# A change to a kernel

A Trainium2 kernel in raw Bass. Each change is traced through the code before it is run; then its result is given, and at the end why.

## The inputs

From the reference program:

~~~python
D_MODEL = 2048
BATCH = 1
SEQ = 256
DEPTH = 1
N_MEM = 256
NORM_EPS = 1e-6
SSD_WIDTH = D_MODEL // 2
SSD_HEAD_DIM = 64
SSD_HEADS = SSD_WIDTH // SSD_HEAD_DIM
SSD_GROUPS = 2
SSD_HEADS_PER_GROUP = SSD_HEADS // SSD_GROUPS
SSD_STATE = 128
SSD_CONV = 4
SSD_CHUNK = 128
SSD_CONV_DIM = SSD_WIDTH + 2 * SSD_GROUPS * SSD_STATE
SSD_IN = SSD_WIDTH + SSD_CONV_DIM + SSD_HEADS
RWKV_WIDTH = D_MODEL - SSD_WIDTH
RWKV_HEAD_DIM = 64
RWKV_HEADS = RWKV_WIDTH // RWKV_HEAD_DIM
RWKV_DECAY_RANK = 96
RWKV_AAA_RANK = 96
RWKV_GATE_RANK = 256
RWKV_IN = 3 * RWKV_WIDTH + RWKV_DECAY_RANK + RWKV_AAA_RANK + RWKV_GATE_RANK
RWKV_LN_EPS = 64e-5
MIX_WIDTH = SSD_WIDTH + RWKV_WIDTH
D_IN = SSD_IN + RWKV_IN
XATTN_HEADS = 4
XATTN_HEAD_DIM = D_MODEL // XATTN_HEADS
D_FF = 4 * D_MODEL
N_Q_HEADS = 16
N_KV_HEADS = 2
HEAD_DIM = 64
Q_PER_KV = N_Q_HEADS // N_KV_HEADS
WINDOW = 128
BLOCK = 128
ATTN_WIDTH = N_Q_HEADS * HEAD_DIM
KV_WIDTH = N_KV_HEADS * HEAD_DIM
SSM_GROUP = 16
def setup_inputs(seed=0):
    out = dict(first_inputs(seed))
    for name, value in second_inputs(seed + 1).items():
        if name != "x":
            out[name + "_2"] = value
    return out
def setup_inputs(seed=0):
    import zlib
    import numpy as np
    out = dict(_drawn_inputs(seed))
    spreads = {}
    factors = {'ssd_conv_b': 5.883,
     'ssd_norm_g': 4.377,
     'rwkv_w2': 6.392,
     'rwkv_a0': 3.647,
     'rwkv_k_k': 4.021,
     'rwkv_k_a': 2.707,
     'rwkv_ln_w': 7.649,
     'rwkv_ln_b': 8.0,
     'norm_x_g': 8.0,
     'norm_mem_g': 8.0,
     'norm_ffn_g': 2.973,
     'attn_norm_g_2': 6.805,
     'b_in_2': 4.392,
     'attn_sinks_2': 17.051,
     'ssm_a_re_2': 64.0,
     'ssm_a_im_2': 30.192,
     'ssm_log_dt_2': 37.48,
     'ssm_b_re_2': 41.376,
     'ssm_b_im_2': 46.216,
     'ssm_c_re_2': 42.456,
     'ssm_c_im_2': 42.584,
     'b_glu_2': 8.0,
     'ffn_norm_g_2': 3.642,
     'conv_b_2': 5.382,
     'final_norm_g_2': 7.755}
    for name, (base, spread) in spreads.items():
        noise = np.random.default_rng([zlib.crc32(name.encode()), seed]).standard_normal(out[name].shape)
        drawn = base * np.exp(spread * noise) if base else spread * noise
        out[name] = __import__('jax').numpy.asarray(drawn.astype(out[name].dtype))
    for name, factor in factors.items():
        out[name] = (out[name] * factor).astype(out[name].dtype)
    return out
~~~

## The kernel

This version passes the check below. Parts that the changes do not touch are left out, as marked.

~~~python
from contextlib import ExitStack
from dataclasses import dataclass
import numpy as np
import concourse.bass as bass
from concourse import mybir
F32 = mybir.dt.float32
F32R = mybir.dt.float32r
I32 = mybir.dt.int32
ACT = mybir.ActivationFunctionType
ALU = mybir.AluOpType
AX = mybir.AxisListType
P = 128
T = 256
# ... lines 14 to 23 left out
RING = 4
RW = 1024 // P
# ... lines 26 to 35 left out
Q = 128
NCH = T // Q
# ... lines 38 to 40 left out
XH, XD = 4, 512
# ... lines 42 to 53 left out
for _i, _n in enumerate(["ident", "upper", "upper_in", "lower", "ones", "half_ones", "blocks", "sel"]
                        + [f"lev{k}" for k in range(LEVEL, LEVELS - 1)] + ["dist", "dist_b"]
                        + ["back"] + [f"back{k}" for k in range(1, RW)]):
    CONST_COLS[_n] = _i * P
def constants():
    i, j = np.arange(P)[:, None], np.arange(P)[None, :]
    lev = [((i >> (k + 1)) == (j >> (k + 1))) & (((j >> k) & 1) == 1) & (((i >> k) & 1) == 0)
           for k in range(LEVEL, LEVELS - 1)]
    dist = (i + P - np.arange(2 * P)[None, :]).astype(np.float32)
# ... lines 63 to 69 stand in the diff
    def __init__(self):
        self.at, self.n = {}, 0
    def add(self, name, cols):
        self.at[name] = (self.n, cols)
        self.n += cols
# ... lines 75 to 124 left out
KINDS = {
    "rwkv": Kind(1, 1), "z": Kind(0, 0, 1), "conv": Kind(3, 1, 1), "acc": Kind(),
    "gained": Kind(0, 0, 1, 1, 1), "emit": Kind(), "sumsq": Kind(0, 0, 1, 1),
    "relu2": Kind(0, 1, 1, 1), "gate": Kind(2, 1, 1), "val": Kind(0, 1, 1, 1),
    "scaled": Kind(), "plain": Kind(), "tok": Kind(), "bias": Kind(0, 1), "sigmoid": Kind(0, 0, 1),
# ... lines 130 to 140 left out
class Stream:
    def __init__(self, nc, stack, dram):
        self.nc, self.dram = nc, dram
        def sb(name, shape, dt=F32):
            return stack.enter_context(nc.sbuf_tensor(name, shape, dt))
        def sem(name):
            return stack.enter_context(nc.semaphore(name))
# ... lines 148 to 156 left out
        self.eps = sb("eps", [P, 8])
# ... lines 158 to 161 left out
        self.acc = stack.enter_context(nc.psum_tensor("acc", [P, 4, 512], F32))
        self.work = stack.enter_context(nc.psum_tensor("work", [P, 4, 512], F32))
# ... lines 164 to 184 left out
    def const(self, name, n=P):
        return self.consts[:, CONST_COLS[name]:CONST_COLS[name] + n]
    def par(self, name, i=None, n=1):
        at, cols = PARAMS.at[name]
# ... lines 189 to 195 left out
    def ring(self, stack, tag, parts=True, raw=None):
        nc = self.nc
        def sb(name, shape, dt=F32):
            return stack.enter_context(nc.sbuf_tensor(name + tag, shape, dt))
# ... lines 200 to 240 left out
    def sp(self, eng, ph, skip=0):
# ... lines 242 to 247 left out
    def load(self, eng, ph, c, n):
        slot = (ph.base["c"] + n) % RING
        at_least(eng, self.s_lo, c + (ph.base["c"] - RING + 1))
        eng.dma_start(self.raw[:, slot, :], ph.w[c + ph.w0]).then_inc(self.s_raw[slot], 16)
    def prefetch(self, eng, ph, raw):
        eng.wait_ge(self.s_lo, ph.base["c"])
        for c in range(RING):
            slot = (ph.base["c"] + c) % RING
            eng.dma_start(raw[:, slot, :], ph.w[c + ph.w0]).then_inc(self.s_raw[slot], 16)
    def act(self, eng, phs, aside=None, emit=None, at=None, last=None, finish=True, beside=None, along=None):
        at = at or phs[-1]
        for ph in phs:
            def step(v, j, ph=ph, last=last):
# ... lines 261 to 273 left out
                if isinstance(v, int) and v == 1 and ph.sum_after:
                    eng.wait_ge(self.s_sum, ph.norm)
                    eng.activation(self.root[:], self.work[:, 3, 0:T], ACT.Sqrt, scale=1.0 / D,
                                   bias=self.eps[:, 0:1]).then_inc(self.s_root, 1)
                    if ph.double:
                        eng.wait_ge(self.s_mean, 1)
                        eng.activation(ph.double.root, ph.double.mean, ACT.Sqrt, scale=1.0 / D,
                                       bias=self.eps[:, 0:1]).then_inc(self.s_root2, 1)
# ... lines 282 to 289 left out
    def act_split(self, eng, ph, v, j, emit=None, squares=None):
# ... lines 291 to 297 left out
    def act_chunk(self, eng, ph, v, j, k):
        c0 = ph.base["c"]
        n = j * ph.nc + k
        slot = (c0 + n) % RING
        eng.wait_ge(self.s_raw[slot], (v - j) * ph.nc * (16 // RING) + 16 * ((c0 + n) // RING + 1))
        at_least(eng, self.s_used, (v - j) * ph.nc + (c0 + n - RING + 1))
        eng.activation(self.hi[:, slot, :], self.raw[:, slot, :], ACT.Copy).then_inc(self.s_hi, 1)
    def emitted(self, ph):
        return ph.after is not None and ph.after.kind == "emit"
    def emit_high(self, eng, ph, pv):
        if ph.src:
            ph.src(eng, pv)
        for i in (2 * pv, 2 * pv + 1):
            ins = eng.activation(ph.out[:, i, 0, :], tile(self.x, i), ACT.Copy, scale=self.par(ph.g, i))
# ... lines 312 to 320 left out
    def act_finish(self, eng, ph, v, s):
# ... lines 322 to 331 left out
        if kind == "gained":
            out = pair(ph.out, v, ph.t0)
            for t in range(2):
                ins = eng.activation(out[:, t, 0, :], tile(self.x, v * 2 + t), ACT.Copy,
                                     scale=self.gain(ph.g, v * 2 + t))
            ins.then_inc(self.s_ghigh, 1)
        if kind in ("gained", "sumsq"):
            for t in range(2 if ph.gsq else 0):
                eng.activation(self.tq2[:, t, :], tile(self.x, v * 2 + t), ACT.Square, scale=self.par(ph.gsq, v * 2 + t))
# ... lines 341 to 350 left out
        elif kind in ("sigmoid", "glu_gate"):
            for t in range(2):
                ins = eng.activation(tile(ph.out, v * 2 + (ph.t0 + t)), self.tb[:, s, t, 3:3 + T],
                                     ACT.Sigmoid, bias=self.par(ph.g, v * 2 + (ph.g0 + t)))
            ins.then_inc(done, 1)
    def dve(self, eng, phs, aside=None, at=None, emit=None, last=None, finish=True, beside=None, along=None):
# ... lines 357 to 385 left out
    def split_low(self, eng, ph, v, j, k):
        n = j * ph.nc + k
        slot = (ph.base["c"] + n) % RING
        eng.wait_ge(self.s_hi, (v - j) * ph.nc + (ph.base["c"] + n + 1))
        eng.tensor_tensor(self.lo[:, slot, :], self.raw[:, slot, :],
                          self.hi[:, slot, :].bitcast(F32), ALU.subtract).then_inc(self.s_lo, 1)
    def evacuate(self, eng, ph, v, s):
        k, b, kind = ph.k, ph.base, ph.kind
        got = self.acc[:, s, :].rearrange("p (t n) -> p t n", t=2)
# ... lines 395 to 399 left out
        def link(ins):
            steps[0] += 1
            ins.then_inc(self.s_link, 1)
            eng.wait_ge(self.s_link, v * k.links + (b["links"] + steps[0]))
        if kind in ("gained", "acc", "sumsq"):
# ... lines 405 to 417 left out
        if kind == "tok":
            at = bass.ds(v * UNIT, UNIT) if not isinstance(v, int) else slice(v * UNIT, (v + 1) * UNIT)
# ... lines 420 to 486 left out
        elif kind == "bias":
# ... lines 488 to 526 left out
    def pe(self, eng, phs, beside=None, along=None):
# ... lines 528 to 537 left out
    def unit(self, eng, ph, v, j, beside=None):
# ... lines 539 to 543 left out
        for k in range(ph.nc):
# ... lines 545 to 547 left out
            slot = (b["c"] + n) % RING
# ... lines 549 to 556 left out
            for t in range(2):
                out = self.acc[:, s, t * T:(t + 1) * T]
                for q in range(CK):
# ... lines 560 to 562 left out
                    if ph.kind == "tok":
                        cols = slice(q * UNIT, (q + 1) * UNIT)
                        toks = slice(t * P, (t + 1) * P)
                        eng.matmul(out, a[:, 0, toks], self.hi[:, slot, cols], start=opens, stop=False)
                        eng.matmul(out, a[:, 1, toks], self.hi[:, slot, cols], start=False, stop=False)
                        ins = eng.matmul(out, a[:, 0, toks], self.lo[:, slot, cols], start=False, stop=closes)
                    else:
                        cols = slice(q * UNIT + t * P, q * UNIT + (t + 1) * P)
                        eng.matmul(out, self.hi[:, slot, cols], a[:, 0, :], start=opens, stop=False)
                        eng.matmul(out, self.hi[:, slot, cols], a[:, 1, :], start=False, stop=False)
                        ins = eng.matmul(out, self.lo[:, slot, cols], a[:, 0, :], start=False, stop=closes)
# ... lines 574 to 576 left out
    def sum_squares(self, eng, ph):
        if self.emitted(ph):
# ... lines 579 to 582 left out
            for kt in range(KT):
                ins = eng.matmul(self.work[:, 3, 0:T], self.const("ones"), ph.after.squares[:, kt, :],
# ... lines 585 to 589 left out
        for t in range(2):
            ins = eng.matmul(self.work[:, 3, 0:T], self.const("ones"), self.sq[:, t, :],
                             start=t == 0, stop=t == 1)
        for t in range(2 if ph.double else 0):
            ins = eng.matmul(self.work[:, 3, T:2 * T], self.const("ones"), self.sq2[:, t, :],
# ... lines 595 to 608 left out
        self.eng, self.s, self.n = eng, s, 0
    def __call__(self, ins):
        self.n += 1
        ins.then_inc(self.s, 1)
        self.eng.wait_ge(self.s, self.n)
def over(ap, n):
# ... lines 615 to 620 stand in the diff
        (self.tw, self.dec, self.icl, self.sg, self.ig, self.cs, self.ex, self.kraw, self.scanned, self.ksq, self.nsum,
         self.nroot, self.ninv, self.nback, self.kkn, self.bon, self.bsum, self.ls, self.ps) = (sem(n) for n in (
             "tanh_ready", "decay_product", "iclr_product", "decays_ready", "iclr_ready", "sums_ready", "exps_ready",
             "kk_raw", "decays_summed", "kk_squared", "norm_sum", "norm_root", "norm_inverse", "norm_back", "kk_normed",
             "bonus_terms", "bonus_sum", "vector_link_m", "scalar_link_m"))
        self.decays = b["f2"][:].rearrange("p a q -> p (a q)")[:, 0:2048]
        self.vts = low[:].rearrange("p a n -> p (a n)")
        self.slot = lambda i: s.work[:, i // 2, (i % 2) * T:(i % 2 + 1) * T]
        self.link = None
    def step(self, ph, v):
        return v if ph is self.conv else self.conv.units + v if ph is self.z else -1
    def pe(self, eng, ph, v):
        n, s, u, low = self.step(ph, v), self.s, self.u, self.low
        if n == 2:
# ... lines 635 to 637 left out
            for j in range(RW):
                eng.matmul(self.slot(j), low[:, 0, j * P:(j + 1) * P], self.b["tanh"][:], start=True,
                           stop=True).then_inc(self.dec, 1)
        elif n == 3:
            for j in range(RW):
                eng.wait_ge(self.sg, j // 2 + 1)
                eng.matmul(self.slot(j), low[:, 1, j * P:(j + 1) * P], u[:, PA0, :], start=True,
                           stop=True).then_inc(self.icl, 1)
# ... lines 646 to 659 stand in the diff
            eng.wait_ge(self.bon, 1)
            eng.wait_ge(self.kkn, 1)
            for q in range(4):
                eng.matmul(s.work[:, q, :], s.const("half_ones"), self.vts[:, 512 * q:512 * q + 512], start=True,
                           stop=True).then_inc(self.bsum, 1)
    def act(self, eng, ph, v):
        n, s, u, b = self.step(ph, v), self.s, self.u, self.b
        f1, f2 = b["f1"], b["f2"]
        if n == 1:
            eng.wait_ge(s.s_evac, self.rw.base["evac"] + self.rw.units)
            eng.activation(b["tanh"][:], u[:, PW0, :], ACT.Tanh).then_inc(self.tw, 1)
        elif n == 2:
            for j in range(RW):
                eng.wait_ge(self.dec, 2 * (j // 2) + 2)
                ins = eng.activation(self.decays[:, j * T:(j + 1) * T], self.slot(j), ACT.Sigmoid, bias=s.par("w0", j))
                if j % 2 == 1:
                    ins.then_inc(self.sg, 1)
        elif n == 3:
            for j in range(RW):
                eng.wait_ge(self.icl, 2 * (j // 2) + 2)
                ins = eng.activation(b["bb"][:, j, :], self.slot(j), ACT.Sigmoid, bias=s.par("a0", j))
            ins.then_inc(self.ig, 1)
            eng.activation(u[:, PG0:PG0 + 2, :], u[:, PG0:PG0 + 2, :], ACT.Sigmoid)
        elif n == 4:
            eng.wait_ge(self.kraw, 1)
            eng.wait_ge(self.scanned, 1)
# ... lines 686 to 692 stand in the diff
            eng.wait_ge(self.ps, 1)
            eng.activation(f1[:], f1[:], ACT.Exp, scale=-E_HALF)
            eng.activation(b["sfac"][:], b["karg"][:], ACT.Exp, scale=-E_HALF).then_inc(self.ex, 1)
    def dve(self, eng, ph, v):
        n, s, u, b = self.step(ph, v), self.s, self.u, self.b
        f1, f2, kk, bb, mid, karg, nrm = (b[t] for t in ("f1", "f2", "kk", "bb", "mid", "karg", "nrm"))
        k = u[:, K0:K0 + RW, :].rearrange("p a t -> p (a t)")
        kkf, bbf = (t[:].rearrange("p a t -> p (a t)") for t in (kk, bb))
        chunks = lambda t: t.rearrange("p (a q) -> p a q", q=Q)
        if n == 1:
            self.link = Link(eng, self.ls)
            eng.wait_ge(s.s_evac, self.rw.base["evac"] + self.rw.units - 1)
            for j in range(RW):
                ins = eng.tensor_scalar(kk[:, j, :], u[:, K0 + j, :], s.par("k_k", j), None, ALU.mult)
            ins.then_inc(self.kraw, 1)
            eng.memset(f1[:, :, 0:1], 0.0)
        elif n == 3:
            for i in range(2 * RW):
                if i % 4 == 0:
                    eng.wait_ge(self.sg, i // 4 + 1)
                ins = eng.tensor_tensor_scan(f1[:, i, 1:Q + 1], s.const("ones"), self.decays[:, i * Q:(i + 1) * Q], 0.0,
                                             ALU.mult, ALU.add)
            ins.then_inc(self.scanned, 1)
        elif n == 5:
            eng.wait_ge(self.scanned, 1)
            f4 = f1[:].rearrange("p (j c) q -> p j c q", c=2)
            eng.tensor_tensor(karg[:], f4[:, :, 0, Q], f4[:, :, 0, Q // 2], ALU.subtract)
            self.link(eng.tensor_copy(mid[:], f1[:, :, Q // 2]))
            eng.tensor_tensor(f1[:], f1[:], spread(mid[:], Q + 1), ALU.subtract)
            eng.tensor_tensor(karg[:], karg[:], mid[:].rearrange("p (j c) -> p j c", c=2)[:, :, 1],
                              ALU.add).then_inc(self.cs, 1)
        elif n == 6:
            eng.wait_ge(self.nroot, 1)
            self.link(eng.tensor_scalar(nrm[:], nrm[:], 1e-12, None, ALU.max))
            eng.reciprocal(nrm[:], nrm[:]).then_inc(self.ninv, 1)
# ... lines 728 to 735 left out
                ins = eng.scalar_tensor_tensor(out=self.vts[:, j * T:(j + 1) * T], in0=u[:, R0 + j, :],
                                               scalar=s.par("r_k", j), in1=u[:, K0 + j, :],
                                               op0=ALU.mult, op1=ALU.mult)
            ins.then_inc(self.bon, 1)
# ... lines 740 to 746 stand in the diff
            eng.wait_ge(self.ex, 1)
            eng.wait_ge(self.bon, 1)
            eng.tensor_tensor(chunks(bbf), chunks(bbf), f2[:, :, 1:Q + 1], ALU.mult)
            eng.tensor_tensor(chunks(k), chunks(k), f2[:, :, 1:Q + 1], ALU.mult)
def rwkv_prepare(nc, dram, s, u, b, low, lw):
    with ExitStack() as st:
# ... lines 753 to 756 left out
        f1, kk, bb, kr, vt, bt, kt, xpk, zpk = (b[n] for n in ("f1", "kk", "bb", "kr", "vt", "bt", "kt", "xpk", "zpk"))
# ... lines 758 to 763 left out
        rows = lambda hh: slice(64 * hh, 64 * hh + 64)
        order = (1, 0)
        def blocks(eng, c, hh, store):
            bank = (s.work, s.acc)[c][:, 2 * hh:2 * hh + 2, :].rearrange("p b n -> p (b n)")
# ... lines 768 to 772 left out
        with nc.Block() as block:
# ... lines 774 to 781 left out
            def _(eng):
                for c in range(NCH):
                    for j in range(RW):
                        ins = eng.transpose(s.acc[:, 2 * c + j // 4, (j % 4) * P:(j % 4 + 1) * P],
                                            u[:, V0 + j, c * Q:(c + 1) * Q], s.const("ident"))
                ins.then_inc(vtr, 1)
                eng.wait_ge(hat, 1)
                for c in order:
# ... lines 790 to 793 left out
                    for j in range(RW):
                        for hh in range(2):
                            ins = eng.matmul((s.work, s.acc)[c][:, 2 * hh + j // 4, (j % 4) * P:(j % 4 + 1) * P],
                                             bb[rows(hh), j, c * Q:(c + 1) * Q], kr[rows(hh), j, c, 0, :],
# ... lines 798 to 801 left out
                for i, src in enumerate((bb, u[:, K0:K0 + RW, :])):
                    for j in range(RW):
                        ins = eng.transpose(s.work[:, 2 * i + j // 4, (j % 4) * P:(j % 4 + 1) * P],
                                            src[:, j, 0:Q], s.const("ident"))
                ins.then_inc(tts, 1)
            @block.scalar
            def _(eng):
                eng.wait_ge(vtr, 1)
                eng.activation(vts, s.acc[:].rearrange("p a b -> p (a b)"), ACT.Copy).then_inc(vcp, 1)
                for i, c in enumerate(order):
                    eng.wait_ge(scd, i + 1)
                    blocks(eng, c, 1, lambda o, i: eng.activation(o, i, ACT.Copy, scale=-1.0)).then_inc(eva, 1)
# ... lines 814 to 817 left out
            def _(eng):
                link = Link(eng, ls)
                for c in range(NCH):
                    ins = eng.tensor_tensor(kr[:, :, c, 0, :], kk[:, :, c * Q:(c + 1) * Q], f4[:, :, c, 0:Q], ALU.mult)
# ... lines 822 to 827 left out
                for c in range(NCH):
                    eng.tensor_tensor(kr[:, :, c, 1, :], u[:, R0:R0 + RW, c * Q:(c + 1) * Q], f4[:, :, c, 1:Q + 1],
# ... lines 830 to 852 left out
def rwkv_chunks(nc, dram, s, u, b, low, lw):
    FIRST = 4
    NL = LEVELS - FIRST
    with ExitStack() as st:
        sem = semaphores(nc, st)
        ab = alloc(nc, st, "ab", [P, 2, 4, 2, Q])
        cr = alloc(nc, st, "cr", [P, 2, 4, 2, Q])
        zm = alloc(nc, st, "zm", [P, 2, 4, Q])
        xm0, xm1, pm, lt = (alloc(nc, st, n, [P, 2, 4, Q // 2]) for n in ("xm", "xm_next", "pm", "lt"))
        rh, us = (b["f2"][:].rearrange("p a q -> p (a q)")[:, at:at + 512].rearrange("p (g n) -> p g n", g=2)
                  for at in (0, 512))
        flat = b["f1"][:].rearrange("p a q -> p (a q)")
        sp = flat[:, 0:RW * P].rearrange("p (j h n) -> p j h n", h=2, n=64)
        xms = xm0, xm1
        bb, kr, vt, bt, kt, sfac, xpk, zpk = (b[n] for n in ("bb", "kr", "vt", "bt", "kt", "sfac", "xpk", "zpk"))
        banks = (s.work, s.acc)
# ... lines 869 to 872 left out
        own = lambda name, p: over(s.const(name)[rows(p), rows(p)], 4)
        diagonal = ((0, 0), (2, 1), (2, 0), (0, 1), (1, 0), (3, 1), (3, 0), (1, 1))
        place = lambda h, n, at: (n + h // 2, slice(at + 64 * (h % 2), at + 64 * (h % 2) + 64))
        side = lambda q: 2 * ((q - FIRST) % 2)
        paired = lambda bk, n, at: bk[:, n:n + 2, at:at + Q].rearrange("p a (h q) -> p a h q", h=2)
        quad = lambda t: t.rearrange("p (a h) q -> p a h q", a=2)
        rows = lambda hh: slice(64 * hh, 64 * hh + 64)
# ... lines 880 to 888 left out
        top, end = slice(0, Q // 2), slice(Q // 2, Q)
        with nc.Block() as block:
# ... lines 891 to 912 left out
            def _(eng):
# ... lines 914 to 919 left out
                for m in range(4):
                    xm = xms[m % 2]
                    mask = over(s.consts[:, CONST_COLS["upper"]:CONST_COLS["upper"] + 2 * Q], 4)
# ... lines 923 to 930 left out
                    for q in range(FIRST, LEVELS):
                        for gi in range(2):
# ... lines 933 to 940 left out
                            if q < LEVELS - 1:
# ... lines 942 to 945 left out
                                for at, to in ((slice(0, P), top),) if q == FIRST else ((end, end), (top, top)):
                                    ins = eng.tensor_tensor(quad(zm[at, gi, :, to]), quad(zm[at, gi, :, top]),
                                                            paired(bk[at], side(q), Q), ALU.subtract)
# ... lines 949 to 967 left out
            def _(eng):
                for m in range(4):
                    for q in range(FIRST, LEVELS):
                        for gi in range(2):
# ... lines 972 to 979 left out
                            if q == LEVELS - 1:
                                eng.wait_ge(rr, it + 1)
                                at_least(eng, ur, it - 1)
                                eng.activation(rh[:, gi], banks[gi][:, 0, 0:256], ACT.Copy,
                                               scale=-1.0).then_inc(rc, 1)
# ... lines 985 to 990 left out
                    for gi in range(2):
# ... lines 992 to 994 left out
                        eng.activation(u[:, R0 + 2 * g:R0 + 2 * g + 2, c * Q:(c + 1) * Q],
# ... lines 996 to 998 left out
            def _(eng):
                def scores(m, n, src, scored):
                    toks = slice(m // 2 * Q, (m // 2 + 1) * Q)
                    for gi in range(2):
# ... lines 1003 to 1008 left out
                        for j, hh, h in heads(it):
                            ins = eng.matmul(bk[:, n + hh, (h % 2) * 2 * Q:(h % 2 + 1) * 2 * Q], src[rows(hh), j, toks],
# ... lines 1011 to 1031 left out
                def joins(m, gi, q):
# ... lines 1033 to 1039 left out
                    if q < LEVELS - 1:
# ... lines 1041 to 1045 left out
                        for h, p in diagonal:
                            n, cols = place(h, side(q), Q)
# ... lines 1048 to 1068 left out
                for m in range(4):
# ... lines 1070 to 1097 left out
                    for gi in range(2):
                        it = 2 * m + gi
                        eng.wait_ge(uc, it + 1)
                        for j, hh, h in heads(it):
                            hd = 2 * j + hh
                            out = banks[gi][64 * hh:64 * hh + 64, 1, (h % 2) * Q:(h % 2 + 1) * Q]
# ... lines 1104 to 1109 left out
                        if c == 0:
                            for j, hh, h in heads(it):
                                hd = 2 * j + hh
                                out = banks[gi][64 * hh:64 * hh + 64, 2, 64 * (h % 2):64 * (h % 2) + 64]
                                cols = slice(64 * hd, 64 * hd + 64)
                                eng.matmul(out, bt[:, cols], us[:, gi, column(h):column(h) + 64], start=True, stop=False)
                                ins = eng.matmul(out, kt[:, cols], vt[:, 0, cols], start=False, stop=True)
                            ins.then_inc(sr, 1)
def rwkv_output(nc, s, u, b, low, lw, wr):
    with ExitStack() as st:
        sem = semaphores(nc, st)
        g2 = low
# ... lines 1122 to 1128 stand in the diff
        bones = s.const("half_ones")
        ms, md, sq, vs, ro, iv, vb, gs, bb, fin, hi, lk = (sem(n) for n in (
            "mean_sums", "centred", "centred_squared", "variance_sums",
            "deviation_ready", "deviation_inverse", "deviation_back", "gate_product", "bonus_biased", "mixed",
            "mixed_high", "vector_link_o"))
        slot = lambda psum, i: psum[:, i // 2, (i % 2) * T:(i % 2 + 1) * T]
        cols = lambda q: slice(512 * q, 512 * q + 512)
        mixed = lambda q, part: s.a0[:, RW + 2 * q:RW + 2 * q + 2, part, :]
        with nc.Block() as block:
# ... lines 1138 to 1141 left out
            def _(eng):
                def gates(j0):
                    for j in range(j0, j0 + 4):
                        for q in range(2):
                            ins = eng.matmul(slot(s.work, j), g2[:, q, j * P:(j + 1) * P], u[:, PG0 + q, :],
                                             start=q == 0, stop=q == 1)
                        if j % 2 == 1:
                            ins.then_inc(gs, 1)
                for q in range(4):
                    eng.matmul(s.acc[:, q, :], bones, flat(y)[:, cols(q)], start=True, stop=True).then_inc(ms, 1)
                for j in range(RW):
# ... lines 1153 to 1168 stand in the diff
            def _(eng):
                for j in range(RW):
                    ins = eng.tensor_scalar(u[:, V0 + j, :], u[:, V0 + j, :], s.par("ln_b", j), None, ALU.add)
                ins.then_inc(bb, 1)
            @block.scalar
            def _(eng):
                eng.activation(s.eps[:, 4:5], s.eps[:, 1:2], ACT.Sqrt)
                for q in range(4):
# ... lines 1177 to 1184 stand in the diff
            @block.vector
            def _(eng):
                link = Link(eng, lk)
                def low_part(q):
                    eng.wait_ge(hi, q + 1)
                    eng.tensor_tensor(mixed(q, 1), yv[:, 2 * q:2 * q + 2, :], mixed(q, 0).bitcast(F32), ALU.subtract)
                for q in range(4):
                    eng.wait_ge(ms, q + 1)
                    eng.scalar_tensor_tensor(out=flat(yv[:])[:, cols(q)], in0=s.acc[:, q, :], scalar=-1.0 / 64,
                                             in1=flat(y)[:, cols(q)], op0=ALU.mult, op1=ALU.add).then_inc(md, 1)
                eng.wait_ge(ro, 1)
                eng.reciprocal(inv[:], inv[:]).then_inc(iv, 1)
# ... lines 1197 to 1204 stand in the diff
                    link(ins)
                    eng.wait_ge(gs, q + 1)
                    eng.tensor_tensor(flat(yv[:])[:, cols(q)], flat(yv[:])[:, cols(q)], s.work[:, q, :],
                                      ALU.mult).then_inc(fin, 1)
# ... lines 1209 to 1212 left out
def rwkv(nc, dram, s, u, low, lw, b, scratch):
    wr = s.phase("w_out_r", "w_out_r", 8, 2, 2, s.a0[:, 8:16], "acc")
    with scratch, ExitStack() as early:
        b.update({n: alloc(nc, early, n, shape) for n, shape in (
            ("kr", [P, RW, NCH, 2, Q]), ("vt", [P, NCH, 1024]), ("bt", [P, 1024]), ("kt", [P, 1024]),
# ... lines 1218 to 1222 left out
class ChunkedScan:
    LEAD = 4
    def __init__(self, nc, st, s, u, sem, wr):
# ... lines 1226 to 1237 left out
        inv = alloc(nc, st, "inv", [P, 2, T])
        segments, starts = (s.work[:, 0, :], s.work[:, 2, :]), (s.work[:, 1, :], s.work[:, 3, :])
        outs = s.acc[:, 2, 0:T], s.acc[:, 3, 0:T]
# ... lines 1241 to 1249 left out
        flat = lambda t: t.rearrange("p a t -> p (a t)")
# ... lines 1251 to 1263 left out
        def turn_inputs(eng, c):
            for j in range(RW):
                ins = eng.transpose(s.acc[:, 2 + j // 4, (j % 4) * P:(j % 4 + 1) * P],
                                    u[:, XS0 + j, c * Q:(c + 1) * Q], s.const("ident"))
            ins.then_inc(xtr, 1)
        def segment(eng, it):
# ... lines 1270 to 1279 left out
            if c == 1:
                at_least(eng, ecr, it - 5)
                eng.matmul(starts[gi], s.const("ones"), rhs, start=True, stop=True)
            eng.matmul(segments[gi], s.const("lower"), rhs, start=True, stop=True).then_inc(sgr, 1)
        def tensor(eng, n):
            if n == 0:
                for c in range(NCH):
                    ins = eng.transpose(s.work[:, 0, c * P:(c + 1) * P], u[:, PW0, c * Q:(c + 1) * Q], s.const("ident"))
                ins.then_inc(dtr, 1)
                for g in range(2):
                    for c in range(NCH):
                        toks = slice(c * Q, (c + 1) * Q)
                        eng.matmul(s.work[:, 1, (2 * g + c) * P:(2 * g + c + 1) * P], u[:, B0 + g, toks],
                                   u[:, C0 + g, toks], start=True, stop=True)
                for g in range(2):
                    ins = eng.transpose(s.work[:, 2, g * P:(g + 1) * P], u[:, B0 + g, 0:Q], s.const("ident"))
                ins.then_inc(bcr, 1)
                turn_inputs(eng, 0)
            elif n == 2:
                eng.wait_ge(dar, 1)
                eng.matmul(s.work[:, 3, 0:NH], s.const("lower"), da[:, 0, :], start=True, stop=True).then_inc(decs, 1)
# ... lines 1301 to 1315 left out
            elif n == 14:
                for g in range(2):
                    eng.wait_ge(sqr, g + 1)
                    for j in range(4):
                        ins = eng.matmul(sums[g], s.const("ones"), sqy[:, 4 * g + j, :], start=j == 0, stop=j == 3)
                    ins.then_inc(smr, 1)
        def scalar(eng):
# ... lines 1323 to 1326 left out
            eng.activation(ex[:], ax[:], ACT.Exp, scale=-1.0).then_inc(exr, 1)
            eng.wait_ge(bcr, 1)
            eng.activation(flat(btok[:]), s.work[:, 2, 0:2 * P], ACT.Copy).then_inc(bck, 1)
# ... lines 1330 to 1351 left out
            for g in range(2):
                eng.wait_ge(smr, g + 1)
                eng.activation(inv[:, g, :], sums[g], ACT.Sqrt, scale=1.0 / 512,
                               bias=s.eps[:, 0:1]).then_inc(inr, 1)
# ... lines 1356 to 1358 left out
        def pool(eng):
            for it in range(4, 8):
# ... lines 1361 to 1363 left out
                eng.tensor_tensor(cx[:, gi], ec[:, gi], over(u[:, C0 + q // 2, Q:2 * Q], 4),
                                  ALU.mult).then_inc(cxr, 1)
        def vector(eng):
# ... lines 1367 to 1392 left out
            def scaled_inputs(c):
                eng.wait_ge(xtr, c + 1)
                eng.tensor_tensor(xdt[:, c, :].rearrange("p (h n) -> p h n", n=64),
                                  s.acc[:, 2:4, :].rearrange("p a (h n) -> p (a h) n", n=64),
# ... lines 1397 to 1406 left out
            eng.tensor_tensor(cbm[:].rearrange("p g c q -> p (g c) q"),
                              s.work[:, 1, :].rearrange("p (g q) -> p g q", q=P), over(s.const("upper_in"), 4),
                              ALU.mult).then_inc(bck, 1)
            def mask(it):
                c, q, gi = it // 4, it % 4, it % 2
                at_least(eng, sgr, it - 1)
                eng.tensor_tensor(dm[:, gi], over(s.const("upper_in"), 4), spread(da[:, c, 4 * q:4 * q + 4], P),
# ... lines 1414 to 1420 left out
            for it in range(8):
# ... lines 1422 to 1429 left out
                for t in range(2):
                    j, toks = 2 * q + t, slice(c * Q, (c + 1) * Q)
# ... lines 1432 to 1436 left out
            for g in range(2):
                h = slice(4 * g, 4 * g + 4)
# ... lines 1439 to 1442 left out
            for g in range(2):
                h = slice(4 * g, 4 * g + 4)
                eng.wait_ge(inr, g + 1)
                eng.wait_ge(sqr, g + 1)
                link(eng.reciprocal(inv[:, g, :], inv[:, g, :]))
                for j in range(4 * g, 4 * g + 4):
                    ins = eng.scalar_tensor_tensor(out=ys[:, j, :], in0=ys[:, j, :], scalar=s.par("ssd_g", j),
                                                   in1=inv[:, g, :], op0=ALU.mult, op1=ALU.mult)
                ins.then_inc(outr, 1)
            for g in range(2):
                h = slice(4 * g, 4 * g + 4)
# ... lines 1454 to 1458 left out
class MemoryNorm:
    def __init__(self, dram, s, vx, kx, scan, sem):
        self.dram, self.s, self.scan = dram, s, scan
        self.flat = vx[:].rearrange("p a n -> p (a n)")
        self.mem = self.flat.rearrange("p (a t) -> p a t", t=T)
# ... lines 1464 to 1468 left out
    def sp(self, eng, q):
# ... lines 1470 to 1472 left out
        eng.dma_start(self.flat[:, q * n:(q + 1) * n], self.dram["mem"][:, q * n:(q + 1) * n]).then_inc(self.loaded[q], 16)
    def pe(self, eng, v):
        if v == 4:
            eng.wait_ge(self.added, 1)
            eng.matmul(self.s.work[:, 0, 0:T], self.s.const("ones"), self.sq[:, 0, :], start=True,
                       stop=True).then_inc(self.summed, 1)
    def act(self, eng, v):
# ... lines 1480 to 1485 left out
        if v == 4:
            eng.wait_ge(self.summed, 1)
            eng.activation(self.root, s.work[:, 0, 0:T], ACT.Sqrt, scale=1.0 / D, bias=s.eps[:, 0:1]).then_inc(self.rooted, 1)
        if v in (6, 7):
            for kt in range(KT // 2 * (v - 6), KT // 2 * (v - 5)):
                if kt % 4 == 0:
                    eng.wait_ge(self.scaled, kt // 4 + 1)
                ins = eng.activation(s.a0[:, kt, 0, :], self.mem[:, kt, :], ACT.Copy, scale=s.par("norm_mem_g", kt))
# ... lines 1494 to 1517 left out
def cross_attention(nc, s, qx, kx, vx, pe_, pt, stats, a1, sem, fo):
    scale = XD ** -0.5
# ... lines 1520 to 1523 left out
    bank = lambda i: (s.work if i < 4 else s.acc)[:, i % 4, :]
    raw = qx[:].rearrange("p (r a) t -> p r (a t)", r=RING)
    with nc.Block() as block:
# ... lines 1527 to 1572 left out
        def _(eng):
            link = Link(eng, lk)
            for i in range(8):
                eng.wait_ge(scd, i + 1)
                link(eng.tensor_reduce(mx[:, i:i + 1], bank(i)[:, 0:T], AX.X, ALU.max))
                eng.tensor_scalar(mx[:, i:i + 1], mx[:, i:i + 1], -scale, None, ALU.mult).then_inc(mxd, 1)
# ... lines 1579 to 1661 left out
class Closing:
# ... lines 1663 to 1679 left out
    def act(self, eng):
        s = self.s
        for kt in range(KT):
            if kt == 4:
                eng.wait_ge(self.summed, 1)
                eng.activation(s.root[:], s.work[:, 3, 0:T], ACT.Sqrt, scale=1.0 / D,
                               bias=s.eps[:, 0:1]).then_inc(self.rooted, 1)
            eng.activation(s.x[:, kt, :], s.x[:, kt, :], ACT.Copy, scale=s.par(self.g, kt)).then_inc(self.gained, 1)
# ... lines 1688 to 1717 left out
        eng.scalar_tensor_tensor(out=s.x[:, kt, :], in0=s.x[:, kt, :], scalar=s.par(g, kt), in1=self.first,
                                 op0=ALU.mult, op1=ALU.mult)
# ... lines 1720 to 1758 left out
        link = self.link = Link(eng, self.links)
# ... lines 1760 to 1780 left out
        link, em, sqs, s = self.link, self.em, self.sqs, self.s
# ... lines 1782 to 1813 left out
        link, em, w1, w2 = self.link, self.em, self.w1, self.w2
# ... lines 1815 to 1843 left out
class WindowAttention:
# ... lines 1845 to 2045 left out
    def bias(self, eng, g, first):
# ... lines 2047 to 2059 left out
        cols = slice(hs[0], hs[-1] + 1)
        sinks = self.s.par("sinks")[:, cols]
        mxs, link = self.mxs[:, n, cols], self.link
# ... lines 2063 to 2069 left out
        cols = slice(hs[0], hs[-1] + 1)
        sm, link = self.sm[:, n, cols], self.link
# ... lines 2072 to 2085 left out
class StateSpace:
# ... lines 2087 to 2132 left out
    def inputs(self, eng, q):
# ... lines 2134 to 2136 left out
        for im in range(2):
            for b in range(QT):
                rows, at = slice(32 * b, 32 * b + 32), (2 * q + im) * P
# ... lines 2140 to 2146 left out
    def outputs(self, eng, q):
# ... lines 2148 to 2151 left out
        for n, k in enumerate((0, 1, 1, 2)):
            for b in range(QT):
                rows, at = slice(32 * b, 32 * b + 32), S5_C + k * P + 32 * b
# ... lines 2155 to 2184 left out
        eng.scalar_tensor_tensor(out=self.ua[:, S2 + q, :], in0=self.ua[:, S2 + q, :], scalar=self.s.par("d2", q),
                                 in1=self.ybank(q), op0=ALU.mult, op1=ALU.add).then_inc(self.mixed, 1)
    def dve(self, eng, previous):
        s, gates = self.s, self.gates
        link = Link(eng, self.lk)
# ... lines 2190 to 2207 left out
        for q in range(4):
# ... lines 2209 to 2211 left out
            for p in range(2):
# ... lines 2213 to 2215 left out
                pr = slice(2 * p, 2 * p + 2)
# ... lines 2217 to 2242 left out
def feed_forwards(nc, dram, s, a1, fo, raw, out_dram, states):
    with ExitStack() as st:
# ... lines 2245 to 2260 left out
        for q in range(4):
            up = s.phase("ffn1", "ffn1", 8, 4, 2, s.a0, "relu2", out=a1, w0=32 * q,
                         after=fo if q == 0 else None, sum_after=q == 0)
            if q < 3:
                down = s.phase("ffn2", "ffn2", 8, 4, 2, a1, "acc", w0=32 * q, after=up)
# ... lines 2266 to 2277 left out
        pa = s.phase("in_a", "w_in_2", GA2 // 2, 4, 2, s.a0, "bias", out=ua, g="b_in", after=ffn[-1], sum_after=True,
# ... lines 2279 to 2295 left out
        for q, t0 in enumerate((0, KT, 2 * KT)):
# ... lines 2297 to 2300 left out
            down = s.phase("down", "down", 8, n // 4, 8 if q == 2 else 2, a2, "sumsq" if q == 2 else "acc",
# ... lines 2302 to 2312 left out
        with nc.Block() as block:
# ... lines 2314 to 2336 left out
            def _(eng):
# ... lines 2338 to 2341 left out
                for v in range(ps.units):
                    s.act_split(eng, ps, v, v)
                    if 2 * v < raw:
                        eng.wait_ge(s.s_free, pw.base["u"] + 2 * v + 2)
                        for i in range(4 * v, 4 * v + 4):
                            eng.activation(ub[:, i, :], ub[:, i, :], ACT.Sigmoid, bias=s.par("b_in", GA2 + i))
# ... lines 2348 to 2406 left out
def alloc(nc, stack, name, shape, dt=F32):
    return stack.enter_context(nc.sbuf_tensor(name, shape, dt))
def zero_pads(eng, s, s_zero):
    eng.memset(s.eps[:, 0:1], EPS)
    eng.memset(s.eps[:, 1:2], RWKV_EPS)
    eng.memset(s.tb[:], 0.0).then_inc(s_zero, 1)
def mixers(nc, dram, s, s_load, s_prm, s_const, s_zero):
    with ExitStack() as st:
        u = alloc(nc, st, "u", [P, U_TILES, T])
        low = alloc(nc, st, "low", [P, 2, 1024])
        sem = semaphores(nc, st)
        lw = sem("low_rank_loaded")
        b = {n: alloc(nc, st, n, shape) for n, shape in (
# ... lines 2420 to 2426 stand in the diff
            s.ring(rg, "_in")
            def loaded(eng, pv):
                if pv % 2 == 0:
                    eng.wait_ge(s_load[pv // 2], 16)
            emit = s.phase("emit", "", KT // 2, 0, 2, None, "emit", out=s.a0, g="norm_mix_g", src=loaded,
# ... lines 2432 to 2439 left out
            with nc.Block() as block:
                @block.sync
                def _(eng):
                    n = KT * T // 4
                    flat = s.x[:].rearrange("p a b -> p (a b)")
                    eng.dma_start(s.prm[:], dram["prm"]).then_inc(s_prm, 16)
                    for c in range(RING):
                        eng.dma_start(flat[:, c * n:(c + 1) * n], dram["x"][:, c * n:(c + 1) * n]).then_inc(s_load[c], 16)
# ... lines 2448 to 2455 left out
                def _(eng):
                    eng.wait_ge(s_zero, 1)
                    eng.activation(s.eps[:, 2:3], s.eps[:, 0:1], ACT.Copy)
# ... lines 2459 to 2472 left out
    rows, cols = a.shape
# ... lines 2474 to 2486 left out
    def cols(a, b):
        return w[:, a:b]
# ... lines 2489 to 2566 left out
~~~

## The check

Each version is built for the chip and then run in the instruction-level simulator with its race detector on. The run must end, and the outputs must be finite and agree with the reference within bounds. A version can fail by a data race, a semaphore race, a deadlock, NaN or inf, wrong values, a read of memory that it has not written, or a refusal by the build. The simulator fills memory that was never written with NaN and refuses most reads of bytes that still belong to an earlier tile.

## Change 1, to the kernel above

~~~diff
--- before.py
+++ after.py
@@ -63,7 +63,7 @@
     dist = np.where((dist >= 0) & (dist < P), dist, 1e32)
     parts = [i == j, i < j, i <= j, i > j, i >= 0 * j, (i // 64) == (j // 64), (i // 16) == (j // 16),
              (j % 16) == 2 * (j // 16) + i // 64] + lev
-    back = [i == 2 * k + j // 64 for k in range(RW)]
+    back = [i % 32 == 2 * k + j // 64 for k in range(RW)]
     square = lambda m: np.asarray(m, np.float32) * np.ones((P, P), np.float32)
     return np.concatenate([square(m) for m in parts] + [dist.astype(np.float32)] + [square(m) for m in back], axis=1)
 class Params:
@@ -615,6 +615,14 @@
     return ap.unsqueeze(1).to_broadcast([ap.shape[0], n, ap.shape[1]])
 def spread(ap, n):
     return ap.unsqueeze(2).to_broadcast([ap.shape[0], ap.shape[1], n])
+def head_rows(j):
+    return slice(32 * (j % 4), 32 * (j % 4) + 32)
+def head_slot(psum, j):
+    return psum[:, j % 4, (j // 4) * T:(j // 4 + 1) * T]
+def head_sums(s, j):
+    return s.const("sel")[:, 16 * (j // 4):16 * (j // 4) + 32]
+def head_back(s, j):
+    return s.const("back", RW * P)[head_rows(j), (j // 4) * P:(j // 4 + 1) * P]
 class MixStart:
     def __init__(self, s, u, low, lw, b, rw, conv, z, sem):
         self.s, self.u, self.low, self.lw, self.b, self.rw, self.conv, self.z = s, u, low, lw, b, rw, conv, z
@@ -646,14 +654,14 @@
         elif n == 5:
             eng.wait_ge(self.ksq, 1)
             for j in range(RW):
-                ins = eng.matmul(s.acc[0:16, 2, 0:T], s.const("sel")[:, 16 * j:16 * j + 16],
-                                 self.decays[:, j * T:(j + 1) * T], start=j == 0, stop=j == RW - 1)
+                ins = eng.matmul(s.acc[head_rows(j), 2, 0:T], head_sums(s, j), self.decays[:, j * T:(j + 1) * T],
+                                 start=j < 4, stop=j >= 4)
             ins.then_inc(self.nsum, 1)
         elif n == 7:
             eng.wait_ge(self.ninv, 1)
             eng.wait_ge(self.ig, 1)
             for j in range(RW):
-                ins = eng.matmul(self.slot(j), s.const("back", RW * P)[0:16, j * P:(j + 1) * P], self.b["nrm"][:],
+                ins = eng.matmul(head_slot(s.work, j), head_back(s, j), self.b["nrm"][head_rows(j), :],
                                  start=True, stop=True)
             ins.then_inc(self.nback, 1)
         elif n == 9:
@@ -686,7 +694,7 @@
             eng.activation(self.decays, b["kk"][:].rearrange("p a t -> p (a t)"), ACT.Square).then_inc(self.ksq, 1)
         elif n == 5:
             eng.wait_ge(self.nsum, 1)
-            eng.activation(b["nrm"][:], s.acc[0:16, 2, 0:T], ACT.Sqrt).then_inc(self.nroot, 1)
+            eng.activation(b["nrm"][:], s.acc[:, 2, 0:T], ACT.Sqrt).then_inc(self.nroot, 1)
         elif n == 7:
             eng.wait_ge(self.cs, 1)
             eng.activation(f2[:], f1[:], ACT.Exp, scale=E_HALF).then_inc(self.ps, 1)
@@ -740,7 +748,10 @@
         elif n == 8:
             eng.wait_ge(self.nback, 1)
             eng.wait_ge(self.ksq, 1)
-            eng.tensor_tensor(kkf, kkf, s.work[:].rearrange("p a b -> p (a b)"), ALU.mult).then_inc(self.kkn, 1)
+            for h in range(2):
+                ins = eng.tensor_tensor(kk[:, 4 * h:4 * h + 4, :], kk[:, 4 * h:4 * h + 4, :],
+                                        s.work[:, :, h * T:(h + 1) * T], ALU.mult)
+            ins.then_inc(self.kkn, 1)
             eng.wait_ge(self.kkn, 1)
             self.link(eng.tensor_tensor(bbf, kkf, bbf, ALU.mult))
         elif n == 9:
@@ -1122,7 +1133,7 @@
         room = alloc(nc, st, "next_room", [P, (NEXT_RING - U_TILES * T - 2 * 1024 - 16 * (Q + 1) - 2 * RW * T)])
         raw = alloc(nc, st, "next_raw", [P, RING, CK * UNIT])
         yv = alloc(nc, st, "yv", [P, RW, T])
-        inv = alloc(nc, st, "yinv", [16, T])
+        inv = alloc(nc, st, "yinv", [P, T])
         kk = b["kk"]
         flat = lambda t: t.rearrange("p a t -> p (a t)")
         y, bonus = u[:, R0:R0 + RW, :], u[:, V0:V0 + RW, :]
@@ -1153,16 +1164,15 @@
                     eng.wait_ge(sq, j // 2 + 1)
                     if j == 0:
                         eng.wait_ge(md, 1)
-                    ins = eng.matmul(s.acc[0:16, 0, 0:T], s.const("sel")[:, 16 * j:16 * j + 16], kk[:, j, :],
-                                     start=j == 0, stop=j == RW - 1)
+                    ins = eng.matmul(s.acc[head_rows(j), 0, 0:T], head_sums(s, j), kk[:, j, :],
+                                     start=j < 4, stop=j >= 4)
                 ins.then_inc(vs, 1)
                 eng.wait_ge(lw, 48)
                 gates(0)
                 eng.wait_ge(iv, 1)
-                for i in range(RW):
-                    ins = eng.matmul(slot(s.acc, i), s.const("back", RW * P)[0:16, i * P:(i + 1) * P], inv[:],
-                                     start=True, stop=True)
-                    if i % 2 == 1:
+                for j in range(RW):
+                    ins = eng.matmul(head_slot(s.acc, j), head_back(s, j), inv[head_rows(j), :], start=True, stop=True)
+                    if j % 4 == 3:
                         ins.then_inc(vb, 1)
                 gates(4)
             @block.gpsimd
@@ -1177,8 +1187,7 @@
                     eng.wait_ge(md, q + 1)
                     eng.activation(flat(kk[:])[:, cols(q)], flat(yv[:])[:, cols(q)], ACT.Square).then_inc(sq, 1)
                 eng.wait_ge(vs, 1)
-                eng.activation(inv[:], s.acc[0:16, 0, 0:T], ACT.Sqrt, scale=1.0 / 64,
-                               bias=s.eps[0:16, 1:2]).then_inc(ro, 1)
+                eng.activation(inv[:], s.acc[:, 0, 0:T], ACT.Sqrt, scale=1.0 / 64, bias=s.eps[:, 1:2]).then_inc(ro, 1)
                 for q in range(4):
                     eng.wait_ge(fin, q + 1)
                     eng.activation(mixed(q, 0), yv[:, 2 * q:2 * q + 2, :], ACT.Copy).then_inc(hi, 1)
@@ -1197,8 +1206,9 @@
                 eng.wait_ge(sq, 4)
                 eng.wait_ge(bb, 1)
                 for q in range(4):
-                    eng.wait_ge(vb, q + 1)
-                    link(eng.tensor_tensor(flat(yv[:])[:, cols(q)], flat(yv[:])[:, cols(q)], s.acc[:, q, :], ALU.mult))
+                    eng.wait_ge(vb, q // 2 + 1)
+                    link(eng.tensor_tensor(yv[:, 2 * q:2 * q + 2, :], yv[:, 2 * q:2 * q + 2, :],
+                                           s.acc[:, 2 * (q % 2):2 * (q % 2) + 2, (q // 2) * T:(q // 2 + 1) * T], ALU.mult))
                     for j in (2 * q, 2 * q + 1):
                         ins = eng.scalar_tensor_tensor(out=yv[:, j, :], in0=yv[:, j, :], scalar=s.par("ln_w", j),
                                                        in1=u[:, V0 + j, :], op0=ALU.mult, op1=ALU.add)
@@ -2420,7 +2430,7 @@
             ("f1", [P, 2 * RW, Q + 1]), ("kk", [P, RW, T]), ("bb", [P, RW, T]))}
         scratch = ExitStack()
         b.update({n: alloc(nc, scratch, n, shape) for n, shape in (
-            ("f2", [P, 2 * RW, Q + 1]), ("tanh", [P, T]), ("nrm", [16, T]), ("mid", [P, 2 * RW]), ("karg", [P, RW]),
+            ("f2", [P, 2 * RW, Q + 1]), ("tanh", [P, T]), ("nrm", [P, T]), ("mid", [P, 2 * RW]), ("karg", [P, RW]),
             ("sfac", [P, RW]))})
         alloc(nc, scratch, "mix_room", [P, 8832 - 2 * 16 * (Q + 1) - 2 * RW * T - 2 * T - 4 * RW])
         with ExitStack() as rg:
~~~

### Trace

1. The diff in order.
   - `constants`: `back[k]` now repeats every 32 rows; same number of columns.
   - Helpers: `head_rows`, `head_slot`, `head_sums` and `head_back` are new and only slice.
   - `MixStart.pe` n=5: sums go to `s.acc[head_rows(j), 2, 0:T]`, 32 rows per tile, two tiles per row group.
   - `MixStart.pe` n=7: 32-row contractions into `head_slot(s.work, j)`.
   - `MixStart.act` n=5: Sqrt over all partitions.
   - `MixStart.dve` n=8: two half multiplies replace one; `kkn` is incremented on the second.
   - `rwkv_output`: `yinv` becomes [P, T]; variance sums land in `s.acc` bank 0; back matmuls land in `head_slot(s.acc, j)`; `vb` is incremented at j=3 and j=7; Sqrt runs over P rows; the vector waits become `q // 2 + 1` with new slices.
   - `mixers`: `nrm` becomes [P, T].

2. Space. `nrm` and `yinv` grow only in partitions, and a tensor with fewer partitions already reserves its bytes on all 128. The term `- 2 * T` in `mix_room` therefore still covers `tanh` and `nrm`. No growth.

3. Is `head_sums` the right matrix? `sel` has a one at column c where c % 16 == 2*(c//16) + i//64.
   - For j=0 the window is columns 0 to 31: ones at 0 and 1, and again at 18 and 19.
   - For j=4 the window is 16 to 47: columns 18 and 19 become local rows 2 and 3, and columns 36 and 37 become local rows 20 and 21.
   - In group 0, rows 0 and 1 hold the heads of tile 0 and rows 2 and 3 those of tile 4. Rows 18 to 21 are duplicates and the others are zero.
   - j=3 and j=7 do the same at partitions 96 to 127.

   The window ends at column 48 at most, inside `sel`.

4. Do the back matrices pick those rows? `head_back(s, j)` takes block j//4, with ones where i % 32 == 2*(j//4) + column//64. That is rows 0 and 1 for j<4, and rows 2 and 3 for j>=4. `nrm[head_rows(j), :]` starts on the same partition. Zero rows of `nrm` become 1e-12 and then 1e12, multiplied by zero weights, so they stay finite. In `yinv` the zero rows become 1/sqrt(eps), also finite. The values agree.

5. Accumulation flags at n=5: `start=j < 4, stop=j >= 4`. The Trainium skill's PSUM page has `first_mm` clear the whole bank only on the quadrants written. j=0 to 3 each clear one distinct quadrant, and j=4 to 7 then add into their own quadrant. Four groups are open at once in one bank, but no two share a quadrant. The last matmul increments `nsum`, and matmuls complete in order, so Sqrt reads 128 written rows. The variance sums follow the same plan in bank 0.

6. Are the operands legal? Outputs start at 0, 32, 64 and 96, the permitted column tiles; `head_back` and `inv[head_rows(j), :]` start together at the same four row tiles. Could two row tiles meet in one bank? `head_slot` uses bank j%4 and the row tile is 32*(j%4), so j and j+4 share both row tile and bank, while different row tiles have different banks. That hazard does not arise among these matmuls.

7. `MixStart` n=7 and n=8. PE waits for `ninv` and `ig`, so the scalar reads of `work` at n=3 are finished before the overwrite. `nback` rises only after j=7, so no matmul is writing when the vector engine reads. For h=0 it reads banks 0 to 3, columns 0 to 255, which are tiles 0 to 3; h=1 reads columns 256 to 511, tiles 4 to 7. Shapes are [P, 4, 256] on both sides. VectorE is a strict FIFO, so `kkn` on the second multiply covers the first; PE's n=9 writes wait for `kkn`.

8. `rwkv_output`, variance sums. Before j=0 PE waits for `sq` 1 and `md` 1. `md` 1 means the vector read of `s.acc[:, 0, :]` is done, over all partitions. Vector reads of banks 1 to 3 may continue elsewhere. `vs` then orders the scalar Sqrt; its bias `s.eps[:, 1:2]` is written over P rows by `zero_pads`. `ro` leads to reciprocal, then `iv`. When PE passes `iv`, bank 0 has been read by Sqrt, and the vector reads of banks 1 to 3 precede the reciprocal in its FIFO. The first four back writes are ordered.

9. Back matmuls against their readers. PE runs:
   - j=0: bank 0, columns 0:256
   - j=1: bank 1, columns 0:256
   - j=2: bank 2, columns 0:256
   - j=3: bank 3, columns 0:256, then `ins.then_inc(vb, 1)` makes `vb` 1
   - j=4: bank 0, columns 256:512
   - j=5, 6, 7: banks 1, 2, 3, columns 256:512, then `vb` is 2

   Values first: q=0 reads banks 0:2 in the low half, tiles 0 and 1; q=1 banks 2:4 low, tiles 2 and 3; q=2 banks 0:2 high, tiles 4 and 5; q=3 banks 2:4 high. The indices are right, and the largest wait is 2 against 2 increments, so nothing hangs.

10. May the vector read for q=0 overlap j=4? The reader waits `eng.wait_ge(vb, q // 2 + 1)`, which is 1, met at j=3. It then reads `s.acc[:, 0:2, 0:T]` on all quadrants. PE has no wait between j=3 and j=4: the loop body is only the matmul and the conditional increment. So j=4 writes bank 0 and j=5 writes bank 1 on all 128 partitions while q=0 may be reading those banks. Columns are disjoint, but the PSUM page states that two engines on one bank and quadrant collide even at disjoint columns, and that guarding is by bank. The removed layout had bank i//2 with `vb` after both halves, so each bank was finished before it was read.

11. Could another wait order them? The vector side's `sq` 4 and `bb` 1 concern ACT and gpsimd work. `sq` 4 was needed before `vs`, hence before `iv`; `bb` comes from gpsimd's bias additions and says nothing of j=4 to 7. The wait on `gs` follows the multiply. `link` chains only the vector engine. Nothing makes q=0 or q=1 wait for `vb` 2, and nothing makes j=4 wait for a vector read. q=1 against j=6 and j=7 (banks 2 and 3) is open likewise. q=2 and q=3 wait for `vb` 2, after the last back matmul; `gates(4)` writes `s.work`, another tensor.

12. Weighing. The arithmetic, flags, shapes and space hold, and `MixStart` is safe because `nback` comes once at the end. The fault is the early `vb` at j=3 with j=4 to 7 returning to the same banks: an unordered PE write and vector read in one bank and quadrant, in every build of this code. The forecast is a race reported as a PSUM bank conflict in `rwkv_output`; the remaining doubt is whether the detector works by bank rather than by bytes.

Verdict before the run: it fails with a data race (chance of passing: 13 in 100).

### Result

The version failed with a data race.

~~~text
PsumBankConflict: PSUM bank conflict (core 0): DVE READ(acc) and the earlier PE WRITE(acc) both use PSUM bank 0, partitions 0-31, and nothing orders them: the earlier instruction is PE instruction #3173 and engine DVE is only synchronized with PE instructions through #3172.
Prior Instruction I-4138 :  PE Matmult out=[dt.float32@acc_set+256:[[2048, 128], [1, 256]]] in=[dt.float32@yinv_set:[[256, 32], [1, 256]], dt.float32@consts_set+1664:[[2560, 32], [1, 128]]] start_tensor_calc=True stop_tensor_calc=True tile_size=(32, 128) tile_position=(0, 0) 
Current Instruction I-4196 : DVE TensorTensor wait:S[deviation_back]>=1 out=[dt.float32@yv_set:[[2048, 128], [1, 512]]] in=[dt.float32@yv_set:[[2048, 128], [1, 512]], dt.float32@acc_set:[[2048, 128], [512, 2], [1, 256]]] op=AluOpType.mult  update:S[vector_link_o]++1
~~~

## Trying a fix

Step 10 found this fault. PE instruction #3173 is the j=4 back matmul, writing bank 0 at `acc_set+256`; the q=0 multiply waits only for `deviation_back` >= 1, reached at j=3. A repair must signal once, after j=7, as `nback` already does in `MixStart`.

~~~diff
--- before.py
+++ after.py
@@ -1173,6 +1173,5 @@
                 for j in range(RW):
                     ins = eng.matmul(head_slot(s.acc, j), head_back(s, j), inv[head_rows(j), :], start=True, stop=True)
-                    if j % 4 == 3:
-                        ins.then_inc(vb, 1)
+                ins.then_inc(vb, 1)
                 gates(4)
             @block.gpsimd
@@ -1207,5 +1206,5 @@
                 eng.wait_ge(bb, 1)
                 for q in range(4):
-                    eng.wait_ge(vb, q // 2 + 1)
+                    eng.wait_ge(vb, 1)
                     link(eng.tensor_tensor(yv[:, 2 * q:2 * q + 2, :], yv[:, 2 * q:2 * q + 2, :],
                                            s.acc[:, 2 * (q % 2):2 * (q % 2) + 2, (q // 2) * T:(q // 2 + 1) * T], ALU.mult))
~~~

With `vb` raised only by the j=7 matmul, and matmuls completing in order, all eight back writes precede every vector read of `acc`. `gates(4)` then writes only `work`, so the printed code shows no other conflict there. One increment meets four waits for 1, so nothing hangs. The 32-row layout is kept. The remaining risk is a fault hidden behind this one, such as an unprinted reader of `acc` or a wrong value. Chance of passing: 90 in 100.

The patched version passed the check.

The run confirms that the race is gone and the values agree; the patched version was not run on a chip. The patch cures the fault. It gives up the overlap of j=6 and j=7 with q=0. "A repair must signal once" is too strong: keeping both increments and waiting for 2 also orders them. "Every vector read of `acc`" is false: the centring reads, `in0=s.acc[:, q, :]`, precede the back writes.

## Why change 1 failed

The deciding rule, from the message and the Trainium skill's PSUM page, is that two engines may not be in one bank and quadrant at once, whatever the columns. In the earlier passing kernel each bank held tiles 2q and 2q+1, and `vb` rose after both.

On a chip an overlap raises `PSUM_COLLISION` (status 1004) and readers mostly get wrong data. That is the page's statement; this kernel was not run on a chip.

The trace in hindsight. The forecast was right. Steps 10 and 11 decided it and hold: the first covers q=0 with j=4 and j=5, the second q=1 with j=6 and j=7 and the absence of any other ordering wait.

The result settles the one doubt left in step 12: the detector works by bank and partition group, since it reported disjoint columns. The further pairs (j=5 with q=0, j=6 and j=7 with q=1) were not run as separate reports; the patched version orders them with the same wait. The deciding lines are printed.

To carry over. When a change moves matmul outputs to different PSUM banks, list for each semaphore count which banks and quadrants later matmuls still write, and compare bank and quadrant, not columns, with what the released reader touches.
